# A change to a kernel

A Trainium2 kernel in Tile. Each change is traced through the code before it is run; then its result is given, and at the end why.

## The inputs

From the reference program:

~~~python
D_MODEL = 2048
BATCH = 1
SEQ = 256
DEPTH = 2
N_MIXERS = 2
N_META = 16
FNET_GROUPS = 8
SSD_EXPAND = 2
D_INNER = SSD_EXPAND * D_MODEL
SSD_HEAD_DIM = 64
SSD_HEADS = D_INNER // SSD_HEAD_DIM
SSD_GROUPS = 8
SSD_STATE = 128
CONV_WIDTH = 5
CHUNK = 256
GN = SSD_GROUPS * SSD_STATE
CONV_DIM = D_INNER + 2 * GN
D_IN_PROJ = D_INNER + CONV_DIM + 2 * SSD_HEADS
D_FF = (((8 * D_MODEL + 2) // 3 + 255) // 256) * 256
N_FNET = (DEPTH + 1) // 2
N_SSD = DEPTH // 2
EPS = 1e-6
kernel_name = "hybrid_fnet_ssd_meta_encoder"
_drawn_inputs = setup_inputs
def setup_inputs(seed: int = 0) -> dict:
    key = jax.random.key(seed)
    ks = jax.random.split(key, 18)
    f32 = jnp.float32
    nrm = lambda k, shape, s: jax.random.normal(k, shape, f32) * s
    dt0 = jnp.exp(jax.random.uniform(ks[9], (N_SSD, 2, SSD_HEADS), f32, math.log(1e-3), math.log(1e-1)))
    return {
        "x": nrm(ks[0], (BATCH, SEQ, D_MODEL), 1.0),
        "meta_tokens": nrm(ks[1], (N_META, D_MODEL), 1.0),
        "norm_mix_w": 1.0 + nrm(ks[2], (DEPTH, D_MODEL), 0.02),
        "norm_ffn_w": 1.0 + nrm(ks[3], (DEPTH, D_MODEL), 0.02),
        "norm_final_w": 1.0 + nrm(ks[4], (D_MODEL,), 0.02),
        "fnet_w_out": nrm(ks[5], (N_FNET, D_MODEL, D_MODEL), D_MODEL ** -0.5),
        "ssd_w_in": nrm(ks[6], (N_SSD, D_MODEL, D_IN_PROJ), D_MODEL ** -0.5),
        "ssd_conv_w": nrm(ks[7], (N_SSD, CONV_WIDTH, CONV_DIM), CONV_WIDTH ** -0.5),
        "ssd_conv_b": nrm(ks[8], (N_SSD, CONV_DIM), 0.01),
        "ssd_dt_bias": dt0 + jnp.log(-jnp.expm1(-dt0)),
        "ssd_a_log": jnp.log(jax.random.uniform(ks[10], (N_SSD, 2, SSD_HEADS), f32, 1.0, 16.0)),
        "ssd_d": 1.0 + nrm(ks[11], (N_SSD, SSD_HEADS), 0.02),
        "ssd_norm_w": 1.0 + nrm(ks[12], (N_SSD, D_INNER), 0.02),
        "ssd_w_out": nrm(ks[13], (N_SSD, D_INNER, D_MODEL), D_INNER ** -0.5),
        "ffn_w_gate": nrm(ks[14], (DEPTH, D_MODEL, D_FF), D_MODEL ** -0.5),
        "ffn_w_up": nrm(ks[15], (DEPTH, D_MODEL, D_FF), D_MODEL ** -0.5),
        "ffn_w_down": nrm(ks[16], (DEPTH, D_FF, D_MODEL), D_FF ** -0.5),
    }
def setup_inputs(seed=0):
    import zlib
    import numpy as np
    out = dict(_drawn_inputs(seed))
    spreads = {}
    factors = {'norm_ffn_w': 3.086,
     'norm_final_w': 2.862,
     'ssd_conv_b': 5.805,
     'ssd_d': 8.0,
     'ssd_norm_w': 4.537}
    for name, (base, spread) in spreads.items():
        noise = np.random.default_rng([zlib.crc32(name.encode()), seed]).standard_normal(out[name].shape)
        drawn = base * np.exp(spread * noise) if base else spread * noise
        out[name] = __import__('jax').numpy.asarray(drawn.astype(out[name].dtype))
    for name, factor in factors.items():
        out[name] = (out[name] * factor).astype(out[name].dtype)
    return out
~~~

## The kernel

This version passes the check below. Parts that the changes do not touch are left out, as marked.

~~~python
from contextlib import ExitStack
import numpy as np
import concourse.bacc as bacc
import concourse.bass as bass
import concourse.tile as tile
from concourse import mybir
from concourse._compat import with_exitstack
from concourse.bass_utils import run_bass_kernel_spmd
F32 = mybir.dt.float32
F32R = mybir.dt.float32r
I32 = mybir.dt.int32
AF = mybir.ActivationFunctionType
ALU = mybir.AluOpType
PSUM = bass.MemoryType.PSUM
DRAM = bass.MemoryType.DRAM
P = 128
D = 2048
NB = D // P
NM = 16
KM = 64 + NM
S = 256
L = NM + S
FG = 8
FD = D // FG
NK = L // 2 + 1
DI = 4096
HD = 64
H = 64
G = 8
HG = H // G
NST = 128
DFF = 5632
NF = DFF // P
EPS = 1e-6
CA = (NM, NM + P)
CB = (NM + P, L)
XC, BC, CC = 0, DI, DI + G * NST
NRAW, NSP = 3, 4
RUN = 1024
LINE = 128
LP = 320
HC = 8
NEG = -1.0e30
@with_exitstack
def encoder(ctx: ExitStack, tc: tile.TileContext, I, out):
    nc = tc.nc
    V, SC, GP, PE = nc.vector, nc.scalar, nc.gpsimd, nc.tensor
    const = ctx.enter_context(tc.tile_pool(name="const", bufs=1))
    wpool = ctx.enter_context(tc.tile_pool(name="wpool", bufs=1))
    npool = ctx.enter_context(tc.tile_pool(name="npool", bufs=1))
    pmm = ctx.enter_context(tc.tile_pool(name="pmm", bufs=4, space=PSUM))
    ptp = ctx.enter_context(tc.tile_pool(name="ptp", bufs=4, space=PSUM))
    dram = ctx.enter_context(tc.tile_pool(name="dram", bufs=1, space=DRAM))
    def mmtile():
        return pmm.tile([P, 512], F32, tag="mm", name="mm")
    def tptile():
        return ptp.tile([P, 512], F32, tag="tp", name="tp")
    const.tile([P, LINE - 32], F32, name="pad")
    hT = const.tile([P, NB, L], F32, name="hT")
    g2 = const.tile([P, 2 * NB * LP], F32R, name="g2")
# ... lines 61 to 63 left out
    ident = const.tile([P, P], F32, name="ident")
    ones = const.tile([P, P], F32, name="ones")
    cols = const.tile([P, 4 * P], F32, name="cols")
    def col(i):
        return cols[:, i : i + 1]
    def wmix(i, b):
        return col(i * NB + b)
    def wffn(i, b):
        return col(32 + i * NB + b)
    def weights(src, k0, nk, c0, ncol, place=16, first=None):
        w = wpool.tile([P, nk, ncol], F32, tag="w", name="w", bufs=NRAW)
        k1 = RUN // ncol
        nc.sync.dma_start(w.rearrange("p (u k) c -> p u (k c)", k=k1),
                          src[k0 // k1 : (k0 + nk) // k1, c0 // ncol].rearrange("u p x -> p u x"))
        parts = []
        n = min(nk, RUN // ncol)
        for k in range(0, nk, n):
            ks = slice(k, k + n)
            at, gap = (place if first is None or k else first), 0
            if place is None:
                at, gap = 16 * ((k0 + k) % 4), 16
            wh, wl = (wpool.tile([P, RUN + LINE // 2], F32R, tag=t, name=t, bufs=NSP)[:, at : at + n * (gap + ncol)]
                      .rearrange("p (k c) -> p k c", c=gap + ncol)[:, :, gap:] for t in ("wh", "wl"))
            with tc.high_priority(offset=70):
                SC.copy(wh, w[:, ks, :])
                V.tensor_tensor(out=wl, in0=w[:, ks, :], in1=wh.bitcast(F32), op=ALU.subtract)
            parts.append((wh, wl))
        return parts
    def mm3(ps, lhs, rhs, start, stop):
        PE.matmul(ps, lhs[0], rhs[0], start=start, stop=False)
        PE.matmul(ps, lhs[0], rhs[1], start=False, stop=False)
        PE.matmul(ps, lhs[1], rhs[0], start=False, stop=stop)
    def wsl(u, k, c0=0, n=P):
        each = u[0][0].shape[1]
        return tuple(x[:, k % each, c0 : c0 + n] for x in u[k // each])
    gh1, gl1 = (x.rearrange("p b t -> p (b t)")[:, : NB * S].rearrange("p (b t) -> p b t", t=S) for x in (gh, gl))
    def gsl(k, a, b=L, wide=False):
        if wide:
            return ghw[:, k, a:b], glw[:, k, a:b]
        if (a, b) == (NM, L):
            return gh1[:, k, :], gl1[:, k, :]
        return gh[:, k, a:b], gl[:, k, a:b]
    def gemm_in(src, c0, lo, wide=False, turn=False):
        n = L - lo
        place = 48 if n == S else 16 if wide or n < L else None
        pss = [mmtile(), mmtile()]
        for k0 in (0, 8):
            u = weights(src, k0, 8, c0, 256, place, 0 if turn and k0 == 0 else None)
            for k in range(8):
                for j in range(2):
                    mm3(pss[j][:, :n], wsl(u, k, j * P), gsl(k0 + k, lo, L, wide), k0 + k == 0, k0 + k == NB - 1)
        return pss
    def rsqrt(pool, x, n, tag):
        yi = pool.tile([P, n], I32, tag=tag + "i", name=tag + "i")
        t = pool.tile([P, n], F32, tag=tag + "t", name=tag + "t")
        y = pool.tile([P, n], F32, tag=tag + "y", name=tag + "y")
        V.tensor_scalar(out=yi, in0=x.bitcast(I32), scalar1=1, scalar2=None, op0=ALU.logical_shift_right)
        V.tensor_scalar(out=y.bitcast(I32), in0=yi, scalar1=-1.0, scalar2=float(0x5F3759DF),
                        op0=ALU.mult, op1=ALU.add)
        for it in range(3):
            V.tensor_tensor(out=t, in0=y, in1=y, op=ALU.mult)
            V.scalar_tensor_tensor(out=t, in0=t, scalar=-0.5, in1=x, op0=ALU.mult, op1=ALU.mult)
            V.scalar_tensor_tensor(out=y, in0=t, scalar=1.5, in1=y, op0=ALU.add, op1=ALU.mult)
        return y
    rbc = npool.tile([P, L], F32, name="rbc")
    ssq = npool.tile([P, L], F32, name="ssq")
    npool.tile([P, L], F32, tag="sq", name="sq", bufs=1)
    npool.tile([P, L], I32, tag="nyi", name="nyi")
    npool.tile([P, LINE // 2], F32, name="pad2")
    def norm_block(b, wcol, lo, wide=False):
        high, low = gsl(b, lo, L, wide)
        SC.activation(high, hT[:, b, lo:], AF.Identity, bias=0.0, scale=wcol)
        V.scalar_tensor_tensor(out=low, in0=hT[:, b, lo:], scalar=wcol,
                               in1=high.bitcast(F32), op0=ALU.mult, op1=ALU.subtract)
        if b == 0:
            SC.activation(ssq[:, lo:], hT[:, b, lo:], AF.Square)
        else:
            sq = npool.tile([P, L], F32, tag="sq", name="sq", bufs=1)
            SC.activation(sq[:, lo:], hT[:, b, lo:], AF.Square)
            GP.tensor_tensor(out=ssq[:, lo:], in0=ssq[:, lo:], in1=sq[:, lo:], op=ALU.add)
    def norm_scale(lo):
        ps = tptile()
        PE.matmul(ps[:, : L - lo], ones, ssq[:, lo:], start=True, stop=True)
        x = npool.tile([P, L], F32, tag="sq", name="nx", bufs=1)
        V.tensor_scalar(out=x[:, lo:], in0=ps[:, : L - lo], scalar1=1.0 / D, scalar2=EPS,
                        op0=ALU.mult, op1=ALU.add)
        yi = npool.tile([P, L], I32, tag="nyi", name="nyi")
        t = npool.tile([P, L], F32, tag="nyi", name="nt")
        y = rbc
        V.tensor_scalar(out=yi[:, lo:], in0=x[:, lo:].bitcast(I32), scalar1=1, scalar2=None,
                        op0=ALU.logical_shift_right)
        V.tensor_scalar(out=y[:, lo:].bitcast(I32), in0=yi[:, lo:], scalar1=-1.0, scalar2=float(0x5F3759DF),
                        op0=ALU.mult, op1=ALU.add)
# ... lines 157 to 162 left out
    with ExitStack() as fx:
        early = fx.enter_context(tc.tile_pool(name="early", bufs=1))
        x = early.tile([P, 2, D], F32, name="x")
        xm = early.tile([KM, D], F32, name="xm")
        feat = early.tile([P, 2, 2, FD], F32, name="feat")
        rows = early.tile([P, 4, P], F32, name="rows")
        xm3 = early.tile([KM, D], F32R, name="xm3")
        fth = early.tile([P, 2, 2, FD], F32R, name="fth")
        ftl = early.tile([P, 2, 2, FD], F32R, name="ftl")
        fh = early.tile([P, NB, L], F32R, name="fh")
        fl = early.tile([P, NB, L], F32R, name="fl")
        tok = (ssq, npool.tile([P, L], F32, tag="sq", name="tok1", bufs=1))
        tokM = rbc[:KM]
        tm3 = spare[:KM, :L]
        th = early.tile([P, 2, L], F32R, name="th")
        tl = early.tile([P, 2, L], F32R, name="tl")
        xh = fh.rearrange("p b t -> p (b t)")[:, : 2 * D].rearrange("p (c d) -> p c d", c=2)
        xl = fl.rearrange("p b t -> p (b t)")[:, : 2 * D].rearrange("p (c d) -> p c d", c=2)
        xin = I["x"][0]
        GP.memset(xm, 0.0)
        V.memset(ones, 1.0)
        SC.dma_start(ident, I["c_ident"])
        for q in range(4):
            nc.sync.dma_start(x[:, 0, q * 512 : (q + 1) * 512], xin[0:P, q * 512 : (q + 1) * 512])
        for i in range(3):
            nc.sync.dma_start(xm[32 * i : 32 * i + NM, :], I["meta_tokens"])
        for q in range(4):
            nc.sync.dma_start(x[:, 1, q * 512 : (q + 1) * 512], xin[P : 2 * P, q * 512 : (q + 1) * 512])
        nc.sync.dma_start(rows, I["vectors"].rearrange("(i r) p -> r i p", r=P))
        for c in range(2):
            nc.sync.dma_start(tok[c], I["c_tok"][:, c])
        nc.sync.dma_start(tokM, I["c_tokm"])
        nc.sync.dma_start(feat, I["c_feat"])
        def high(c, qs):
            SC.copy(xh[:, c, qs], x[:, c, qs])
            GP.tensor_tensor(out=xl[:, c, qs], in0=x[:, c, qs], in1=xh[:, c, qs].bitcast(F32), op=ALU.subtract)
        def highM(qs):
            SC.copy(xm3[:, qs], xm[:, qs])
            GP.tensor_tensor(out=xm3[64:KM, qs], in0=xm[64:KM, qs], in1=xm3[64:KM, qs].bitcast(F32), op=ALU.subtract)
        def transposes(c, q):
            ps = tptile()
            for j in range(4):
                b = 4 * q + j
                PE.transpose(ps[:, j * P : (j + 1) * P], x[:, c, b * P : (b + 1) * P], ident)
            return ps
        def residual(c, q, ps):
            lo = (CA, CB)[c][0]
            SC.copy(hT[:, 4 * q : 4 * q + 4, lo : lo + P], ps.rearrange("p (b t) -> p b t", t=P))
        quarters = [slice(q * 512, (q + 1) * 512) for q in range(4)]
        ms3 = early.tile([P, 3], F32, name="ms3")
        bst = early.tile([P, 2, 4, 6], F32, name="bst")
        mv = early.tile([P, 2, 2], F32, name="mv")
        ssm = early.tile([P, 1], F32, name="ssm")
        V.memset(ms3, 1.0)
        def mean_square(c):
            V.bn_aggr(out=mv[:, c, :], in_=bst[:, c])
            V.scalar_tensor_tensor(out=ms3[:, c : c + 1], in0=mv[:, c, 0:1], scalar=mv[:, c, 0:1],
                                   in1=mv[:, c, 1:2], op0=ALU.mult, op1=ALU.add)
        def table(c, r):
            SC.activation(th[:, c, :], tok[c], AF.Identity, bias=0.0, scale=r)
            V.scalar_tensor_tensor(out=tl[:, c, :], in0=tok[c], scalar=r, in1=th[:, c, :].bitcast(F32),
                                   op0=ALU.mult, op1=ALU.subtract)
        with tc.manual_schedule():
            pss = []
            for q, qs in enumerate(quarters):
                V.bn_stats(out=bst[:, 0, q, :], in_=x[:, 0, qs])
                pss.append(transposes(0, q))
                high(0, qs)
            mean_square(0)
            V.tensor_scalar(out=ms3[:, 0:1], in0=ms3[:, 0:1], scalar1=EPS, scalar2=None, op0=ALU.add)
            rA = rsqrt(early, ms3[:, 0:1], 1, "rA")
            residual(0, 0, pss[0])
            residual(0, 1, pss[1])
            SC.activation(gl.rearrange("p b t -> p (b t)")[:KM, :D], xm, AF.Square, accum_out=ssm[:KM])
            residual(0, 2, pss[2])
            residual(0, 3, pss[3])
            ps = mmtile()
            for b in range(NB):
                PE.transpose(ps[:, b * NM : (b + 1) * NM], xm[:NM, b * P : (b + 1) * P], ident[:NM, :NM])
            SC.copy(hT[:, :, 0:NM], ps[:, : NB * NM].rearrange("p (b t) -> p b t", t=NM))
            pss = []
            for q, qs in enumerate(quarters):
                V.bn_stats(out=bst[:, 1, q, :], in_=x[:, 1, qs])
                pss.append(transposes(1, q))
            high(1, quarters[0])
            residual(1, 0, pss[0])
            residual(1, 1, pss[1])
            ps = mmtile()
            for i in range(4):
                PE.transpose(ps[:, i * P : (i + 1) * P], rows[:, i, :], ident)
            mean_square(1)
            V.tensor_scalar(out=ms3[:KM, 2:3], in0=ssm[:KM], scalar1=1.0 / D, scalar2=None, op0=ALU.mult)
            V.tensor_scalar(out=ms3[:, 1:3], in0=ms3[:, 1:3], scalar1=EPS, scalar2=None, op0=ALU.add)
            table(0, rA)
            rB = rsqrt(early, ms3[:, 1:3], 2, "rB")
            highM(quarters[0])
            SC.copy(cols, ps)
            residual(1, 2, pss[2])
            residual(1, 3, pss[3])
            table(1, rB[:, 0:1])
            SC.activation(tm3, tokM, AF.Identity, bias=0.0, scale=rB[:KM, 1:2])
            V.scalar_tensor_tensor(out=tm3[32 : 32 + NM, :], in0=tokM[32 : 32 + NM, :],
                                   scalar=rB[32 : 32 + NM, 1:2], in1=tm3[32 : 32 + NM, :].bitcast(F32),
                                   op0=ALU.mult, op1=ALU.subtract)
            high(1, quarters[1])
            highM(quarters[1])
            for b0, nb in ((0, 8), (8, 4), (12, 4)):
                bl = range(b0, b0 + nb)
                pss = [mmtile() if b % 2 else tptile() for b in bl]
                for c in range(2):
                    for b, ps in zip(bl, pss):
                        bs = slice(b * P, (b + 1) * P)
                        mm3(ps[:, :L], (xh[:, c, bs], xl[:, c, bs]), (th[:, c, :], tl[:, c, :]), c == 0, False)
                        if c == 1:
                            PE.matmul(ps[:, :L], xm3[:, bs], tm3, start=False, stop=True)
                for b, ps in zip(bl, pss):
                    if b in (0, 4):
                        high(1, quarters[b // 4 + 2])
                        highM(quarters[b // 4 + 2])
                    if b == 8:
                        SC.copy(fth, feat)
                        V.tensor_tensor(out=ftl, in0=feat, in1=fth.bitcast(F32), op=ALU.subtract)
                    SC.activation(gh[:, b, :], ps[:, :L], AF.Identity, bias=0.0, scale=wmix(0, b))
                    V.scalar_tensor_tensor(out=gl[:, b, :], in0=ps[:, :L], scalar=wmix(0, b),
                                           in1=gh[:, b, :].bitcast(F32), op0=ALU.mult, op1=ALU.subtract)
        vh4 = gh.rearrange("p (u b) k -> p u b k", b=2)
        vl4 = gl.rearrange("p (u b) k -> p u b k", b=2)
        fh4 = fh.rearrange("p (u b) t -> p u b t", b=2)
        fl4 = fl.rearrange("p (u b) t -> p u b t", b=2)
        for g0, ng in ((0, 3), (3, 3), (6, 2)):
            gs = slice(g0, g0 + ng)
            for j in range(2):
                js = slice(j * P, (j + 1) * P)
                pa, pb = mmtile(), mmtile()
                for i, (pi, ks) in enumerate(((pa, slice(0, NK + 1)), (pb, slice(NK - 1, L)))):
                    for kb in range(2):
                        mm3(pi[:, : ng * (ks.stop - ks.start)], (fth[:, i, kb, js], ftl[:, i, kb, js]),
                            (vh4[:, gs, kb, ks], vl4[:, gs, kb, ks]), kb == 0, kb == 1)
                room = x[:, j, :]
                sb = room[:, : ng * (NK - 2)].rearrange("p (u k) -> p u k", k=NK - 2)
                f = room[:, 512 : 512 + ng * L].rearrange("p (u t) -> p u t", t=L)
                pav = pa[:, : ng * (NK + 1)].rearrange("p (u k) -> p u k", k=NK + 1)
                SC.copy(sb, pb[:, : ng * (NK - 1)].rearrange("p (u k) -> p u k", k=NK - 1)[:, :, 1:])
                SC.copy(f[:, :, 0 : NK : NK - 1], pav[:, :, 0 : NK : NK - 1])
                V.tensor_tensor(out=f[:, :, 1 : NK - 1], in0=pav[:, :, 1 : NK - 1], in1=sb, op=ALU.subtract)
                V.tensor_tensor(out=f[:, :, L - 1 : NK - 1 : -1], in0=pav[:, :, 1 : NK - 1], in1=sb, op=ALU.add)
                SC.copy(fh4[:, gs, j, :], f)
                V.tensor_tensor(out=fl4[:, gs, j, :], in0=f, in1=fh4[:, gs, j, :].bitcast(F32), op=ALU.subtract)
        for mp in range(NB // 2):
            pss = [mmtile(), mmtile()]
            for k0 in (0, 8):
                u = weights(I["fnet_w_out"], k0, 8, mp * 256, 256, None)
                for k in range(8):
                    for j in range(2):
                        mm3(pss[j][:, :L], wsl(u, k, j * P), (fh[:, k0 + k, :], fl[:, k0 + k, :]),
                            k0 + k == 0, k0 + k == NB - 1)
            for j in range(2):
                m = 2 * mp + j
                V.tensor_tensor(out=hT[:, m, :], in0=pss[j][:, :L], in1=hT[:, m, :], op=ALU.add)
                norm_block(m, wffn(0, m), 0, True)
    def swiglu(layer, lo, tmp, pieces, down):
        n = L - lo
        wg, wu = I["ffn_w_gate"][layer], I["ffn_w_up"][layer]
        pending, f0 = None, 0
        for nf in pieces:
            hh = tmp.tile([P, HC, n + -n % 64], F32R, tag="hh", name="hh", bufs=2)[:, :, :n]
            hl = tmp.tile([P, HC, n + -n % 64], F32R, tag="hl", name="hl", bufs=2)[:, :, :n]
            for fp in range(nf // 2):
                c0 = (f0 + 2 * fp) * P
                s2 = []
                gate = gemm_in(wg, c0, lo, lo == 0, lo > 0 and fp == 0)
                if c0 == 0:
                    norm_scale(lo)
                for ps in gate:
                    t1 = tmp.tile([P, n], F32, tag="t1", name="t1", bufs=2)
                    V.tensor_tensor(out=t1, in0=ps[:, :n], in1=rbc[:, lo:], op=ALU.mult)
                    s1 = tmp.tile([P, n], F32, tag="s1", name="s1", bufs=3)
                    SC.activation(s1, t1, AF.Silu)
                    GP.tensor_tensor(out=s1, in0=s1, in1=rbc[:, lo:], op=ALU.mult)
                    s2.append(s1)
                for j, ps in enumerate(gemm_in(wu, c0, lo, lo == 0, lo > 0 and c0 == 0)):
                    f = 2 * fp + j
                    t2 = tmp.tile([P, n], F32, tag="t2", name="t2", bufs=2)
                    V.tensor_tensor(out=t2, in0=ps[:, :n], in1=s2[j], op=ALU.mult)
                    SC.copy(hh[:, f, :], t2)
                    GP.tensor_tensor(out=hl[:, f, :], in0=t2, in1=hh[:, f, :].bitcast(F32), op=ALU.subtract)
            if pending is not None:
                down(*pending)
            pending = (f0, nf, hh, hl)
            f0 += nf
        down(*pending)
    with ExitStack() as fx:
        tmp = fx.enter_context(tc.tile_pool(name="ffn0", bufs=1))
        def down0(f0, nf, hh, hl):
            for mp in range(NB // 2):
                pss = [mmtile(), mmtile()]
                u = weights(I["w_down0"], f0, nf, mp * 256, 256)
                for k in range(nf):
                    for j in range(2):
                        mm3(pss[j][:, :L], wsl(u, k, j * P), (hh[:, k, :], hl[:, k, :]), k == 0, k == nf - 1)
                for j in range(2):
                    m = 2 * mp + j
                    V.tensor_tensor(out=hT[:, m, :], in0=pss[j][:, :L], in1=hT[:, m, :], op=ALU.add)
                    if f0 + nf == NF:
                        norm_block(m, wmix(1, m), 0)
        swiglu(0, 0, tmp, (4, 8, 8, 8, 8, 8), down0)
    with ExitStack() as fx:
        sc0 = fx.enter_context(tc.tile_pool(name="ssdc", bufs=1))
        w_out = I["ssd_w_out"]
        tm = sc0.tile([P, 5, P], F32, name="tm")
        tmM = sc0.tile([NM, H], F32, name="tmM")
        decA = sc0.tile([P, H], F32, name="decA")
        dsk = sc0.tile([P, H], F32, name="dsk")
        rtok = sc0.tile([P, 2 + 2 * 8], F32, name="rtok")[:, 0:2]
        scr = dram.tile([P, 2 * P], F32, name="scr")
        GP.dma_start(dsk, I["ssd_d"][0].partition_broadcast(P))
        sp = fx.enter_context(tc.tile_pool(name="ssd", bufs=1))
        so = fx.enter_context(tc.tile_pool(name="ssdo", bufs=1))
        def heads(ap, n=P):
            return ap.unsqueeze(2).broadcast_to([n, HG, HD])
        def byhead(ap):
            return ap.rearrange("p (e d) -> p e d", d=HD)
        def pbtile():
            return sp.tile([P, HG * P], F32, tag="pb", name="pb", bufs=4)
        sched = {}
        clock = [0]
        def later(n, fn):
            sched.setdefault(clock[0] + n, []).append(fn)
        def slot_done():
            for fn in sched.pop(clock[0], []):
                fn()
            clock[0] += 1
        def step_sizes():
            u = weights(I["w_dt"], 0, NB, 0, P)
            ps = mmtile()
            for k in range(NB):
                mm3(ps[:, :L], wsl(u, k), gsl(k, 0), k == 0, k == NB - 1)
            norm_scale(0)
            pr = tptile()
            PE.matmul(pr[:, 0:1], ssq[:, CA[0] : CA[1]], ones[:, 0:1], start=True, stop=True)
            PE.matmul(pr[:, 1:2], ssq[:, CB[0] : CB[1]], ones[:, 0:1], start=True, stop=True)
            mst = sc0.tile([P, 2], F32, name="mst")
            V.tensor_scalar(out=mst, in0=pr[:, 0:2], scalar1=1.0 / D, scalar2=EPS, op0=ALU.mult, op1=ALU.add)
# ... lines 406 to 411 left out
            acol = sc0.tile([P, 1], F32, name="acol")
            SC.activation(acol, col(65), AF.Exp)
            V.scalar_tensor_tensor(out=t, in0=v, scalar=-1.0, in1=v, op0=ALU.mult, op1=ALU.max)
            SC.activation(t, t, AF.Exp, scale=-1.0)
            V.tensor_scalar(out=q, in0=t, scalar1=2.0, scalar2=None, op0=ALU.add)
            V.reciprocal(q, q)
# ... lines 418 to 427 left out
            SC.activation(ld, dt, AF.Ln)
            for a, b in ((0, NM), CA, CB):
                V.tensor_tensor_scan(out=incl[:, a:b], data0=ones[:, : b - a], data1=dA[:, a:b], initial=0.0,
                                     op0=ALU.mult, op1=ALU.add)
# ... lines 432 to 466 left out
        def conv(ps, blk, lo, dst):
            n = L - lo
            u = so.tile([P, L], F32, tag="cu", name="cu", bufs=2)
            V.tensor_tensor(out=u[:, :n], in0=ps[:, :n], in1=rbc[:, lo:], op=ALU.mult)
            a = so.tile([P, L], F32, tag="ca", name="ca", bufs=2)
            def w(j):
                return col(114 + j * 48 + blk)
            SC.activation(a[:, :n], u[:, :n], AF.Identity, bias=col(66 + blk), scale=w(2))
            for j, (o0, o1, i0) in ((0, (2, n, 0)), (1, (1, n, 0)), (3, (0, n - 1, 1)), (4, (0, n - 2, 2))):
                V.scalar_tensor_tensor(out=a[:, o0:o1], in0=u[:, i0 : i0 + o1 - o0], scalar=w(j),
                                       in1=a[:, o0:o1], op0=ALU.mult, op1=ALU.add)
            SC.activation(dst, a[:, :n], AF.Silu)
        def to_tokens(src, dst, dstM):
            ps = tptile()
            PE.transpose(ps[:, 0:P], src[:, CA[0] : CA[1]], ident)
            PE.transpose(ps[:, P : 2 * P], src[:, CB[0] : CB[1]], ident)
            PE.transpose(ps[:NM, 2 * P : 3 * P], src[:, 0:NM], ident)
            SC.copy(dst, ps[:, : 2 * P].rearrange("p (c d) -> p c d", d=P))
            SC.copy(dstM, ps[:NM, 2 * P : 3 * P])
        def out_group(gi, q, yh, yl):
            u = weights(w_out, gi * 4, 4, q * 512, 512, 48, None if q % 2 else 0)
            for jp in range(2):
                pss = [mmtile(), mmtile()]
                for k in range(4):
                    for j in range(2):
                        mm3(pss[j][:, :S], wsl(u, k, (2 * jp + j) * P), (yh[k], yl[k]), k == 0, k == 3)
                for j, ps in enumerate(pss):
                    m = 4 * q + 2 * jp + j
                    V.tensor_tensor(out=hT[:, m, NM:], in0=ps[:, :S], in1=hT[:, m, NM:], op=ALU.add)
                    if gi == G - 1:
                        norm_block(m, wffn(1, m), NM)
        def group_rest(gi, cT, btok, btokM, xt, xtM, zs, cb):
# ... lines 499 to 502 left out
            def kernels(c):
                for d in range(2):
                    pb = pbs[gi, c, d]
                    o, sgn = ((fo, 1.0), (bo, -1.0))[d]
                    for e in range(HG):
                        SC.activation(pb[:, e, :], pb[:, e, :], AF.Exp, bias=tm[:, c, o + e : o + e + 1], scale=sgn)
                k = pbs[gi, c, 0]
                V.tensor_tensor(out=k, in0=k, in1=pbs[gi, c, 1], op=ALU.add)
                V.tensor_tensor(out=k, in0=k, in1=cb[:, c, :].unsqueeze(1).broadcast_to([P, HG, P]),
                                op=ALU.mult)
                kern[c] = k
            xw = sp.tile([P, 2, 512], F32, tag="xw", name="xw", bufs=1)
            xwM = xtM
            st = sp.tile([P, 3, 512], F32, tag="st", name="st", bufs=1)
            def weigh():
                GP.tensor_tensor(out=byhead(xw[:, 0, :]), in0=byhead(xt[:, 0, :]),
                                 in1=heads(tm[:, 2, fo : fo + HG]), op=ALU.mult)
                GP.tensor_tensor(out=byhead(xw[:, 1, :]), in0=byhead(xt[:, 1, :]),
                                 in1=heads(tm[:, 3, bo : bo + HG]), op=ALU.mult)
                GP.tensor_tensor(out=byhead(xwM), in0=byhead(xtM), in1=heads(tmM[:, fo : fo + HG], NM), op=ALU.mult)
            def states():
                ps = tptile()
                PE.matmul(ps, btM, xwM, start=True, stop=True)
                SC.copy(st[:, 0, :], ps)
                ps = tptile()
                PE.matmul(ps, bt[:, 0, :], xw[:, 0, :], start=True, stop=True)
                GP.tensor_tensor(out=byhead(st[:, 1, :]), in0=byhead(st[:, 0, :]),
                                 in1=heads(decA[:, fo : fo + HG]), op=ALU.mult)
                V.tensor_tensor(out=st[:, 1, :], in0=ps, in1=st[:, 1, :], op=ALU.add)
                ps = tptile()
                PE.matmul(ps, bt[:, 1, :], xw[:, 1, :], start=True, stop=True)
                SC.copy(st[:, 2, :], ps)
            sums = so.tile([P, 2], F32, tag="sums", name="sums", bufs=2)
            gated = []
            def mix(c):
                if c == 0:
                    gated.append(sp.tile([P, 2, 512], F32, tag="yg", name="yg", bufs=1))
# ... lines 540 to 543 left out
                V.tensor_tensor(out=byhead(yc), in0=byhead(po),
                                in1=heads(tm[:, 4 if c == 0 else 3, fo : fo + HG]), op=ALU.mult)
                xd = sp.tile([P, 512], F32, tag="xd", name="xd", bufs=1)
                GP.tensor_tensor(out=byhead(xd), in0=byhead(xt[:, c, :]),
                                 in1=heads(dsk[:, fo : fo + HG]), op=ALU.mult)
                if c == 0:
                    po = tptile()
                    PE.matmul(po, ct[:, cs], st[:, 2, :], start=True, stop=True)
                    yb = sp.tile([P, 512], F32, tag="yb", name="yb", bufs=1)
                    V.tensor_tensor(out=byhead(yb), in0=byhead(po),
                                    in1=heads(tm[:, 2, bo : bo + HG]), op=ALU.mult)
                    GP.tensor_tensor(out=xd, in0=xd, in1=yb, op=ALU.add)
                V.tensor_tensor(out=yc, in0=yc, in1=xd, op=ALU.add)
                py = tptile()
                for e in range(HG):
                    PE.matmul(py[:, e * HD : (e + 1) * HD], kern[c][:, e, :],
                              xt[:, c, e * HD : (e + 1) * HD], start=True, stop=True)
                V.tensor_tensor(out=yc, in0=py, in1=yc, op=ALU.add)
                V.tensor_tensor(out=yc, in0=yc, in1=zs[:, c, :], op=ALU.mult)
                sqj = sp.tile([P, 512], F32, tag="yb", name="sqj", bufs=1)
                SC.activation(sqj, yc, AF.Square, accum_out=sums[:, c : c + 1])
            if gj == 0:
                yl2 = sp.tile([P, 2, S], F32R, tag="yl2", name="yl2", bufs=1)
                room = [spare[:, j * S : (j + 1) * S] for j in range(6)] + [yl2[:, j, :] for j in range(2)]
            else:
                y8 = sp.tile([P, 8, S], F32R, tag="y8", name="y8", bufs=1)
                room = [y8[:, j, :] for j in range(8)]
            yh, yl = room[:4], room[4:]
            def norm():
                V.tensor_scalar(out=sums, in0=sums, scalar1=1.0 / 512, scalar2=EPS, op0=ALU.mult, op1=ALU.add)
                rg = rsqrt(so, sums, 2, "rg")
                later(1, lambda: back(rg))
            def back(rg):
                dg = sp.tile([P, 2, P], F32, tag="dg", name="dg", bufs=1)
                V.tensor_tensor(out=dg, in0=ident.unsqueeze(1).broadcast_to([P, 2, P]),
                                in1=rg.unsqueeze(2).broadcast_to([P, 2, P]), op=ALU.mult)
                for c in range(2):
                    ps = tptile()
                    for j in range(4):
                        PE.matmul(ps[:, j * P : (j + 1) * P], gated[0][:, c, j * P : (j + 1) * P], dg[:, c, :],
                                  start=True, stop=True)
                    for j in range(4):
                        pj, wj = ps[:, j * P : (j + 1) * P], col(354 + 4 * gi + j)
                        yhj = yh[j][:, c * P : (c + 1) * P]
                        SC.activation(yhj, pj, AF.Identity, bias=0.0, scale=wj)
                        V.scalar_tensor_tensor(out=yl[j][:, c * P : (c + 1) * P], in0=pj, scalar=wj,
                                               in1=yhj.bitcast(F32), op0=ALU.mult, op1=ALU.subtract)
            drop(gi)
            weigh()
# ... lines 593 to 601 left out
        def decays(gi):
            for c in range(2):
                for d in range(2):
                    pb = pbtile().rearrange("p (e l) -> p e l", l=P)
                    GP.dma_start(pb, scr[d * H + gi * HG : d * H + (gi + 1) * HG, c * P : (c + 1) * P]
                                 .partition_broadcast(P))
                    pbs[gi, c, d] = pb
        def drop(gi):
            for c in range(2):
                for d in range(2):
                    pb = pbs[gi, c, d]
                    sgn = 1 if d == 0 else -1
                    GP.affine_select(out=pb, in_=pb, pattern=[[0, HG], [sgn, P]], compare_op=ALU.is_ge,
                                     fill=sgn * NEG, base=0, channel_multiplier=-sgn)
        step_sizes()
# ... lines 617 to 619 left out
        for gi in range(G):
            if gi % 2 == 0:
                bT = so.tile([P, 2, L], F32, tag="bT", name="bT", bufs=2)
                cT = so.tile([P, 2, S + 2], F32, tag="cT", name="cT", bufs=1)
                btok = sp.tile([P, 2, 2, P], F32, tag="btok", name="btok", bufs=2)
                btokM = sp.tile([NM, 2, P], F32, tag="btokM", name="btokM", bufs=2)
                for j, ps in enumerate(gemm_in(I["w_xbc"], BC + gi * P, 0)):
                    conv(ps, 32 + gi + j, 0, bT[:, j, :])
                    later(1, lambda j=j, bT=bT, btok=btok, btokM=btokM:
                          to_tokens(bT[:, j, :], btok[:, j], btokM[:, j, :]))
                slot_done()
                for j, ps in enumerate(gemm_in(I["w_xbc"], CC + gi * P, NM - 2)):
                    conv(ps, 40 + gi + j, NM - 2, cT[:, j, :])
                slot_done()
            xt = sp.tile([P, 2, 512], F32, tag="xt", name="xt", bufs=2)
            xtM = sp.tile([NM, 512], F32, tag="xtM", name="xtM", bufs=1)
            cb = sp.tile([P, 2, P], F32, tag="cb", name="cb", bufs=1)
            def source_target(gj=gi % 2, cb=cb, bT=bT, cT=cT):
                ps = tptile()
                for c, (a, b) in enumerate((CA, CB)):
                    PE.matmul(ps[:, c * P : (c + 1) * P], bT[:, gj, a:b], cT[:, gj, 2 + c * P : 2 + (c + 1) * P],
                              start=True, stop=True)
                SC.copy(cb, ps[:, : 2 * P].rearrange("p (c l) -> p c l", l=P))
            later(1, source_target)
            for h2 in range(2):
                for j, ps in enumerate(gemm_in(I["w_xbc"], XC + gi * 512 + h2 * 256, 0)):
                    bj = 2 * h2 + j
                    xs = so.tile([P, L], F32, tag="xs", name="xs", bufs=4)
# ... lines 648 to 651 left out
            zs = sp.tile([P, 2, 512], F32, tag="zs", name="zs", bufs=1)
            pz = [mmtile(), mmtile()]
            for k in range(NB):
                if k % 4 == 0:
                    u = weights(I["w_z"], k, 4, gi * 512, 512, None)
                for c, (a, b) in enumerate((CA, CB)):
                    mm3(pz[c], gsl(k, a, b), wsl(u, k % 4, 0, 512), k == 0, k == NB - 1)
            for c in range(2):
                SC.activation(zs[:, c, :], pz[c], AF.Silu, scale=rtok[:, c : c + 1])
            rest = (gi, cT, btok, btokM, xt, xtM, zs, cb)
            later(0, lambda rest=rest: outs.__setitem__(rest[0], group_rest(*rest)))
            slot_done()
            for go in (gi - 2, gi - 1) if gi == G - 1 else (gi - 2,):
                if go >= 0:
                    for h2 in range(2):
                        for q in (2 * h2, 2 * h2 + 1):
                            out_group(go, q, *outs[go])
                            if go == G - 2 and h2 == 1:
                                slot_done()
                        if not (go == G - 2 and h2 == 1):
                            slot_done()
        while sched:
            slot_done()
        for q in range(4):
            out_group(G - 1, q, *outs[G - 1])
    with ExitStack() as fx:
        tmp = fx.enter_context(tc.tile_pool(name="ffn1", bufs=1))
        htok = tmp.tile([P, 2, D], F32, name="htok")
        fw = tmp.tile([P, D], F32, name="fw")
        GP.dma_start(fw, I["norm_final_w"].partition_broadcast(P))
        sqj = tmp.tile([P, 512], F32, name="fsq")
        small = tmp.tile([P, LINE], F32, name="fsmall")
        sums = small[:, 0:8].rearrange("p (c q) -> p c q", c=2)
        ms = small[:, 8:10]
        def down1(f0, nf, hh, hl):
            if f0 == 0:
                for q in range(4):
                    for c, (a, b) in enumerate((CA, CB)):
                        ps = tptile()
                        for j in range(4):
                            PE.transpose(ps[:, j * P : (j + 1) * P], hT[:, 4 * q + j, a:b], ident)
                        SC.copy(htok[:, c, q * 512 : (q + 1) * 512], ps)
            last = f0 + nf == NF
            def add(c, q, pd):
                hc = htok[:, c, q * 512 : (q + 1) * 512]
                V.tensor_tensor(out=hc, in0=pd, in1=hc, op=ALU.add)
                if last:
                    SC.activation(sqj, hc, AF.Square, accum_out=sums[:, c, q : q + 1])
                    if c == 0:
                        V.tensor_tensor(out=hc, in0=hc, in1=fw[:, q * 512 : (q + 1) * 512], op=ALU.mult)
            def product(c, q, us, pd, ks):
                ts = slice(c * P, (c + 1) * P)
                for k in ks:
                    mm3(pd, (hh[:, k, ts], hl[:, k, ts]), wsl(us[k // 4], k % 4, 0, 512), k == 0, k == nf - 1)
            def units(q):
                return [weights(I["w_down1"], f0 + k0, min(4, nf), q * 512, 512, 0) for k0 in range(0, nf, 4)]
            if not last:
                for q in range(4):
                    us = units(q)
                    pds = [mmtile(), mmtile()]
                    for k in range(nf):
                        for c in range(2):
                            product(c, q, us, pds[c], (k,))
                    for c in range(2):
                        add(c, q, pds[c])
                return
            us = [units(q) for q in range(4)]
            for c in range(2):
                for q in range(4):
                    pd = mmtile()
                    product(c, q, us[q], pd, range(nf))
                    add(c, q, pd)
                final_norm(c)
        def final_norm(c):
            mc = ms[:, c : c + 1]
            V.tensor_reduce(out=mc, in_=sums[:, c, :], op=ALU.add, axis=mybir.AxisListType.X)
            V.tensor_scalar(out=mc, in0=mc, scalar1=1.0 / D, scalar2=EPS, op0=ALU.mult, op1=ALU.add)
            rf = rsqrt(tmp, mc, 1, f"rf{c}")
            for q in range(4):
                qs = slice(q * 512, (q + 1) * 512)
                hc = htok[:, c, qs]
                if c == 1:
                    V.scalar_tensor_tensor(out=hc, in0=hc, scalar=rf, in1=fw[:, qs], op0=ALU.mult, op1=ALU.mult)
                else:
                    SC.activation(hc, hc, AF.Identity, bias=0.0, scale=rf)
                nc.sync.dma_start(out[0, c * P : (c + 1) * P, qs], hc)
        swiglu(1, NM, tmp, (8, 8, 8, 8, 8, 2, 2), down1)
def tables():
    t = np.arange(L)[:, None]
    k = np.arange(NK)[None, :]
    th = 2 * np.pi * ((t * k) % L) / L
    s = 1.0 / np.sqrt(L * FD)
    tk = np.concatenate([np.cos(th), np.sin(th[:, 1 : NK - 1])], 1) * s
    tok = tk[NM:].reshape(2, P, L).transpose(1, 0, 2)
    tokm = np.zeros((KM, L))
    for i in range(3):
        tokm[32 * i : 32 * i + NM] = tk[:NM]
    d = np.arange(FD)
    ph = 2 * np.pi * ((d[:, None] * d[None, :]) % FD) / FD
    feat = np.stack([np.cos(ph), np.sin(ph)], 0).reshape(2, 2, P, FD).transpose(2, 0, 1, 3)
    c = {"c_ident": np.eye(P), "c_tok": tok, "c_tokm": tokm, "c_feat": feat}
    return {n: np.ascontiguousarray(a, dtype=np.float32) for n, a in c.items()}
_PLAIN = ["x", "meta_tokens", "norm_final_w", "ssd_d"]
_VECTORS = ["norm_mix_w", "norm_ffn_w", "ssd_dt_bias", "ssd_a_log", "ssd_conv_b", "ssd_conv_w", "ssd_norm_w"]
def blocks(w, ncol):
    k = RUN // ncol
    m = w.reshape(*w.shape[:-2], w.shape[-2] // (k * P), k, P, w.shape[-1] // ncol, ncol)
    m = np.moveaxis(m, (-2, -3, -4), (-4, -3, -2))
    return np.ascontiguousarray(m).reshape(*m.shape[:-2], RUN)
# ... lines 761 to 777 left out
def kernel(**inputs):
    arrays = arrays_of(inputs)
    nc = bacc.Bacc("TRN2", target_bir_lowering=False, num_devices=1)
    I = {n: nc.dram_tensor(n, a.shape, mybir.dt.from_np(a.dtype), kind="ExternalInput").ap()
         for n, a in arrays.items()}
    out = nc.dram_tensor("out", (1, S, D), F32, kind="ExternalOutput").ap()
    with tile.TileContext(nc) as tc:
        encoder(tc, I, out)
    r = run_bass_kernel_spmd(nc, [arrays], core_ids=[0])
    return r.results[0]["out"]
~~~

## The check

Each version is built for the chip and then run in the instruction-level simulator with its race detector on. The run must end, and the outputs must be finite and agree with the reference within bounds. A version can fail by a data race, a semaphore race, a deadlock, NaN or inf, wrong values, a read of memory that it has not written, or a refusal by the build. The simulator fills memory that was never written with NaN and refuses most reads of bytes that still belong to an earlier tile. Tile gives a tile its slot at its first write; tiles of one tag take their slots in the order in which the code first writes them, while other ready work may be reordered; a deadlock over slots is found when the kernel is built.

## Change 1, to the kernel above

~~~diff
--- before.py
+++ after.py
@@ -231,50 +231,50 @@
             mean_square(0)
             V.tensor_scalar(out=ms3[:, 0:1], in0=ms3[:, 0:1], scalar1=EPS, scalar2=None, op0=ALU.add)
             rA = rsqrt(early, ms3[:, 0:1], 1, "rA")
-            residual(0, 0, pss[0])
-            residual(0, 1, pss[1])
+            for q in range(3):
+                residual(0, q, pss[q])
             SC.activation(gl.rearrange("p b t -> p (b t)")[:KM, :D], xm, AF.Square, accum_out=ssm[:KM])
-            residual(0, 2, pss[2])
+            psm = mmtile()
+            for b in range(NB):
+                PE.transpose(psm[:, b * NM : (b + 1) * NM], xm[:NM, b * P : (b + 1) * P], ident[:NM, :NM])
+            V.bn_stats(out=bst[:, 1, 0, :], in_=x[:, 1, quarters[0]])
+            table(0, rA)
+            high(1, quarters[0])
             residual(0, 3, pss[3])
-            ps = mmtile()
-            for b in range(NB):
-                PE.transpose(ps[:, b * NM : (b + 1) * NM], xm[:NM, b * P : (b + 1) * P], ident[:NM, :NM])
-            SC.copy(hT[:, :, 0:NM], ps[:, : NB * NM].rearrange("p (b t) -> p b t", t=NM))
-            pss = []
-            for q, qs in enumerate(quarters):
-                V.bn_stats(out=bst[:, 1, q, :], in_=x[:, 1, qs])
-                pss.append(transposes(1, q))
-            high(1, quarters[0])
-            residual(1, 0, pss[0])
-            residual(1, 1, pss[1])
-            ps = mmtile()
-            for i in range(4):
-                PE.transpose(ps[:, i * P : (i + 1) * P], rows[:, i, :], ident)
+            SC.copy(hT[:, :, 0:NM], psm[:, : NB * NM].rearrange("p (b t) -> p b t", t=NM))
+            highM(quarters[0])
+            for q in range(1, 4):
+                V.bn_stats(out=bst[:, 1, q, :], in_=x[:, 1, quarters[q]])
             mean_square(1)
             V.tensor_scalar(out=ms3[:KM, 2:3], in0=ssm[:KM], scalar1=1.0 / D, scalar2=None, op0=ALU.mult)
             V.tensor_scalar(out=ms3[:, 1:3], in0=ms3[:, 1:3], scalar1=EPS, scalar2=None, op0=ALU.add)
-            table(0, rA)
             rB = rsqrt(early, ms3[:, 1:3], 2, "rB")
-            highM(quarters[0])
-            SC.copy(cols, ps)
-            residual(1, 2, pss[2])
-            residual(1, 3, pss[3])
-            table(1, rB[:, 0:1])
-            SC.activation(tm3, tokM, AF.Identity, bias=0.0, scale=rB[:KM, 1:2])
-            V.scalar_tensor_tensor(out=tm3[32 : 32 + NM, :], in0=tokM[32 : 32 + NM, :],
-                                   scalar=rB[32 : 32 + NM, 1:2], in1=tm3[32 : 32 + NM, :].bitcast(F32),
-                                   op0=ALU.mult, op1=ALU.subtract)
-            high(1, quarters[1])
-            highM(quarters[1])
             for b0, nb in ((0, 8), (8, 4), (12, 4)):
                 bl = range(b0, b0 + nb)
-                pss = [mmtile() if b % 2 else tptile() for b in bl]
+                pss = []
                 for c in range(2):
-                    for b, ps in zip(bl, pss):
+                    for b in bl:
                         bs = slice(b * P, (b + 1) * P)
+                        if c == 0:
+                            if b == 7:
+                                psr = tptile()
+                                for i in range(4):
+                                    PE.transpose(psr[:, i * P : (i + 1) * P], rows[:, i, :], ident)
+                                SC.copy(cols, psr)
+                                high(1, quarters[1])
+                                highM(quarters[1])
+                            pss.append(mmtile() if b % 2 else tptile())
+                        ps = pss[b - b0]
                         mm3(ps[:, :L], (xh[:, c, bs], xl[:, c, bs]), (th[:, c, :], tl[:, c, :]), c == 0, False)
                         if c == 1:
                             PE.matmul(ps[:, :L], xm3[:, bs], tm3, start=False, stop=True)
+                    if (b0, c) == (0, 0):
+                        table(1, rB[:, 0:1])
+                        SC.activation(tm3, tokM, AF.Identity, bias=0.0, scale=rB[:KM, 1:2])
+                        V.scalar_tensor_tensor(out=tm3[32 : 32 + NM, :], in0=tokM[32 : 32 + NM, :],
+                                               scalar=rB[32 : 32 + NM, 1:2],
+                                               in1=tm3[32 : 32 + NM, :].bitcast(F32),
+                                               op0=ALU.mult, op1=ALU.subtract)
                 for b, ps in zip(bl, pss):
                     if b in (0, 4):
                         high(1, quarters[b // 4 + 2])
@@ -285,6 +285,9 @@
                     SC.activation(gh[:, b, :], ps[:, :L], AF.Identity, bias=0.0, scale=wmix(0, b))
                     V.scalar_tensor_tensor(out=gl[:, b, :], in0=ps[:, :L], scalar=wmix(0, b),
                                            in1=gh[:, b, :].bitcast(F32), op0=ALU.mult, op1=ALU.subtract)
+                if b0:
+                    for q in (b0 // 4 * 2 - 4, b0 // 4 * 2 - 3):
+                        residual(1, q, transposes(1, q))
         vh4 = gh.rearrange("p (u b) k -> p u b k", b=2)
         vl4 = gl.rearrange("p (u b) k -> p u b k", b=2)
         fh4 = fh.rearrange("p (u b) t -> p u b t", b=2)
@@ -681,8 +684,9 @@
         GP.dma_start(fw, I["norm_final_w"].partition_broadcast(P))
         sqj = tmp.tile([P, 512], F32, name="fsq")
         small = tmp.tile([P, LINE], F32, name="fsmall")
-        sums = small[:, 0:8].rearrange("p (c q) -> p c q", c=2)
-        ms = small[:, 8:10]
+        sums = small[:, 0:10].rearrange("p (c q) -> p c q", c=2)
+        ms = small[:, 10:12]
+        V.memset(sums[:, 0, 4:5], 0.0)
         def down1(f0, nf, hh, hl):
             if f0 == 0:
                 for q in range(4):
@@ -692,17 +696,20 @@
                             PE.transpose(ps[:, j * P : (j + 1) * P], hT[:, 4 * q + j, a:b], ident)
                         SC.copy(htok[:, c, q * 512 : (q + 1) * 512], ps)
             last = f0 + nf == NF
-            def add(c, q, pd):
-                hc = htok[:, c, q * 512 : (q + 1) * 512]
-                V.tensor_tensor(out=hc, in0=pd, in1=hc, op=ALU.add)
+            def add(c, q, pd, n0=0, n=512):
+                hc = htok[:, c, q * 512 + n0 : q * 512 + n0 + n]
+                V.tensor_tensor(out=hc, in0=pd[:, :n], in1=hc, op=ALU.add)
                 if last:
-                    SC.activation(sqj, hc, AF.Square, accum_out=sums[:, c, q : q + 1])
+                    i = q + (n0 > 0)
+                    SC.activation(sqj[:, :n], hc, AF.Square, accum_out=sums[:, c, i : i + 1])
                     if c == 0:
                         V.tensor_tensor(out=hc, in0=hc, in1=fw[:, q * 512 : (q + 1) * 512], op=ALU.mult)
-            def product(c, q, us, pd, ks):
+                    elif q < 2:
+                        GP.tensor_tensor(out=hc, in0=hc, in1=fw[:, q * 512 : (q + 1) * 512], op=ALU.mult)
+            def product(c, q, us, pd, ks, n0=0, n=512):
                 ts = slice(c * P, (c + 1) * P)
                 for k in ks:
-                    mm3(pd, (hh[:, k, ts], hl[:, k, ts]), wsl(us[k // 4], k % 4, 0, 512), k == 0, k == nf - 1)
+                    mm3(pd[:, :n], (hh[:, k, ts], hl[:, k, ts]), wsl(us[k // 4], k % 4, n0, n), k == 0, k == nf - 1)
             def units(q):
                 return [weights(I["w_down1"], f0 + k0, min(4, nf), q * 512, 512, 0) for k0 in range(0, nf, 4)]
             if not last:
@@ -718,23 +725,24 @@
             us = [units(q) for q in range(4)]
             for c in range(2):
                 for q in range(4):
-                    pd = mmtile()
-                    product(c, q, us[q], pd, range(nf))
-                    add(c, q, pd)
+                    for n0, n in ((0, 256), (256, 256)) if (c, q) == (1, 3) else ((0, 512),):
+                        pd = mmtile()
+                        product(c, q, us[q], pd, range(nf), n0, n)
+                        add(c, q, pd, n0, n)
                 final_norm(c)
         def final_norm(c):
             mc = ms[:, c : c + 1]
             V.tensor_reduce(out=mc, in_=sums[:, c, :], op=ALU.add, axis=mybir.AxisListType.X)
             V.tensor_scalar(out=mc, in0=mc, scalar1=1.0 / D, scalar2=EPS, op0=ALU.mult, op1=ALU.add)
             rf = rsqrt(tmp, mc, 1, f"rf{c}")
-            for q in range(4):
+            for q in (0, 2, 1, 3):
                 qs = slice(q * 512, (q + 1) * 512)
                 hc = htok[:, c, qs]
-                if c == 1:
+                if c == 1 and q >= 2:
                     V.scalar_tensor_tensor(out=hc, in0=hc, scalar=rf, in1=fw[:, qs], op0=ALU.mult, op1=ALU.mult)
                 else:
                     SC.activation(hc, hc, AF.Identity, bias=0.0, scale=rf)
-                nc.sync.dma_start(out[0, c * P : (c + 1) * P, qs], hc)
+                (SC if (c, q) == (1, 1) else nc.sync).dma_start(out[0, c * P : (c + 1) * P, qs], hc)
         swiglu(1, NM, tmp, (8, 8, 8, 8, 8, 2, 2), down1)
 def tables():
     t = np.arange(L)[:, None]
~~~

### Trace

1. The diff, hunk by hunk.
 - Prologue order: `residual(0, q, pss[q])` runs for q = 0..2, and `residual(0, 3, ...)` comes later. The meta transposes go to `psm` (tag "mm"). `table(0, rA)`, `high(1, quarters[0])` and `highM(quarters[0])` come earlier.
 - The four early `transposes(1, q)` calls (tag "tp") and their residuals leave this place.
 - Token product: `pss` is filled tile by tile inside the c == 0 pass. At b == 7 a new `psr = tptile()` receives the `rows` transposes and `SC.copy(cols, psr)` empties it. `table(1, ...)` and `tm3` move to after the first c == 0 pass.
 - After the groups with b0 = 8 and 12: `residual(1, q, transposes(1, q))`.
 - Last block: `sums` grows to columns 0:10, `ms` is 10:12, and a memset covers `sums[:, 0, 4:5]`.
 - `add` and `product` take `n0, n`, and GP multiplies by `fw` for c = 1, q < 2.
 - The last product is split into two 256-column halves. The final loop order is 0, 2, 1, 3, with one DMA issued from SC.

2. First residuals. `transposes(0, q)` takes four "tp" tiles, and `ptp` has `bufs=4`, so all four slots are used. The residuals for q = 0, 1, 2 empty three, and `residual(0, 3, pss[3])` empties the fourth after `high(1, quarters[0])`. Nothing between asks for another "tp" tile, because `psm` is "mm". That part flows.

3. `psm` in "mm". It is the first tile of that tag. Sixteen transposes write columns 0..255, and `SC.copy(hT[:, :, 0:NM], psm[:, : NB * NM]...)` reads exactly those. The slot is released by that copy, which waits on nothing later.

4. Who writes `cols`, `th`, `tm3` and `xm3` before they are read? `th[:, 0]` and `tl[:, 0]` come from `table(0, rA)`, ahead of the product. `th[:, 1]` and `tm3` are written after the first c == 0 pass, and of the matmuls only those of c == 1 read them. `xh[:, 1]` quarter 1 and `xm3` quarter 1 are written at b == 7, before any c == 1 trip. Quarters 2 and 3 come in the first evacuation loop at b = 0 and 4, before group (8, 4). `cols` is written from `psr` and first read by `wmix(0, b)` in the evacuation. As data order this is complete.

5. Slots in group (0, 8), trip by trip, with c = 0. The expression is `mmtile() if b % 2 else tptile()`.
 - b = 0: "tp" tile 5, in the slot freed by `residual(0, 0)`.
 - b = 1: "mm" tile 2.
 - b = 2: "tp" tile 6. b = 3: "mm" tile 3.
 - b = 4: "tp" tile 7. b = 5: "mm" tile 4.
 - b = 6: "tp" tile 8, in the slot freed by `residual(0, 3)`.
 - b = 7: first `psr = tptile()`, "tp" tile 9; afterwards "mm" tile 5, which can reuse the slot of `psm`.
 After b = 6 the four "tp" slots hold the partial sums of blocks 0, 2, 4 and 6.

6. Question: can one of those four slots be free when the first `rows` transpose writes `psr`? A slot is released after the last accessor of its tile. For block 0 the accessors are the c == 0 matmuls, the c == 1 matmuls with `PE.matmul(ps[:, :L], xm3[:, bs], tm3, start=False, stop=True)`, then `SC.activation(gh[:, b, :], ps[:, :L], AF.Identity, bias=0.0, scale=wmix(0, b))` and the V instruction that writes `gl`. All are written after `psr`. Blocks 2, 4 and 6 have the same list.

7. Question: could a different order still let block 0 finish first, for instance the c == 1 matmuls ahead of the `rows` transposes? `manual_schedule` encloses this block, and the code writes them later. Even with matmuls moved, the reader of block 0 needs `wmix(0, 0)`, which is `col(0)` of `cols`. The only writer of `cols` printed is `SC.copy(cols, psr)`, and it reads `psr`. So `psr` needs a slot, the slot needs the activation on block 0, 2, 4 or 6, every such activation needs `cols`, and `cols` needs `psr`. The cycle does not depend on engine order.

8. Is there spare PSUM? The pools hold 4 + 4 tiles of [128, 512] fp32, each 2 KiB per partition. The Trainium skill's PSUM page gives 8 banks of 2 KiB per partition, so all banks are pooled. The replaced code put these transposes in an `mmtile()` when no block sum was held, and wrote its copy to `cols` before the product loop. That separation is gone here.

9. Later transposes. `b0 // 4 * 2 - 4` gives q = 0, 1 for b0 = 8 and q = 2, 3 for b0 = 12. Each tile is emptied directly by its residual, after the group's sums were read. `x[:, 1]` is overwritten as `room` only afterwards.

10. Final block. `sums` is [128, 2, 5]; c = 0 writes columns 0..3 and the memset writes column 4. For c = 1, `i = q + (n0 > 0)` gives 0, 1, 2, 3, 4, so for each c all five values are written before its `tensor_reduce`. `ms` at 10:12 does not overlap. The halves use `wsl(..., n0, n)` and `hc` shifted by `n0`, and both agree.

11. `fw` for c = 1: q = 0, 1 are multiplied on GP after the Square and then scaled by `rf` on SC; q = 2, 3 use the combined V instruction. Each quarter gets `fw` once. The GP operands `hc` and `fw` are in SBUF, so the skill's rule that GpSimd cannot access PSUM is kept. The DMA from SC is a plain store.

12. Weighing. The last block and the moved residuals close. The ninth "tp" tile cannot get a slot on any schedule, since its four holders all wait for `cols`, which is made from it. Slot deadlocks are found when the kernel is built, so this is met before any value is computed. The forecast is a deadlock over PSUM slots of tag "tp" at `psr`.

Verdict before the run: it deadlocks (chance of passing: 3 in 100).

### Result

The version deadlocked.

~~~text
DeadlockException: Deadlock detected!
Tile tp_252 (needed by I-253, InstMatmult from kernel.py::262) is waiting for a slot of tag 'tp' (without tag= or offset=, a tile's tag is its name) of pool 'ptp' (bufs=4); all of that tag's slots are held by tp_224, tp_232, tp_240, tp_248.
Tile wh_685 (needed by I-687, InstTensorCopy from kernel.py::88) is waiting for a slot of tag 'wh' (without tag= or offset=, a tile's tag is its name) of pool 'wpool' (bufs=4); all of that tag's slots are held by wh_557, wh_561, wh_615, wh_619.
Tile w_871 (needed by I-872, InstDMACopy from kernel.py::76) is waiting for a slot of tag 'w' (without tag= or offset=, a tile's tag is its name) of pool 'wpool' (bufs=3); all of that tag's slots are held by w_683, w_741, w_813.
If the tiles on a line above must be live at the same time, raise bufs= for their tag or give some of them another tag.
  line 792, in kernel: with tile.TileContext(nc) as tc:
~~~

## Trying a fix

Steps 5 to 7 found this. `tp_252` is `psr`, and its holders `tp_224`, `tp_232`, `tp_240` and `tp_248` are blocks 0, 2, 4 and 6, which cannot be emptied before `cols` exists. The waits of `wh_685` and `w_871` lie downstream. The repair must give `psr` a slot free of block sums.

~~~diff
--- before.py
+++ after.py
@@ -258,5 +258,5 @@
                         if c == 0:
                             if b == 7:
-                                psr = tptile()
+                                psr = mmtile()
                                 for i in range(4):
                                     PE.transpose(psr[:, i * P : (i + 1) * P], rows[:, i, :], ident)
~~~

Before `psr`, tag "mm" holds `psm` and blocks 1, 3 and 5, four tiles in four slots. `psr` takes the slot of `psm`, freed by the copy into `hT`; block 7 then takes the slot of `psr`, freed by `SC.copy(cols, psr)`. Neither copy needs a block sum, and both precede `table(1, ...)` on SC. Tag "tp" keeps four blocks. The remaining risk is a second fault hidden in the moved residuals or the split last product, whose counts agree. Chance of passing: 90 in 100.

The patched version passed the check.

The pass confirms that moving `psr` to tag "mm" removes the cycle, and that no second fault stopped the check; the patched version was not run on a chip. The patch cures the fault and keeps the late `rows` transposes. It gives up a little freedom: `psr` waits for the copy out of `psm`, and block 7's "mm" tile for `SC.copy(cols, psr)`. Moving `psr` with its `rows` transposes and the copy to `cols` ahead of block 6's first matmul should also break the cycle with the tag left "tp": only blocks 0, 2 and 4 then hold slots, and block 6 can take the slot that the copy frees. Moving the `tptile()` call alone would not, because a tile gets its slot at its first write. Neither was run.

## Why change 1 failed

A slot is released after the last accessor of its tile, so when every slot of a tag is taken, at least one holder's last accessor must be able to run without what the new tile produces. The rule comes from the code (`bufs=4`) and the message. Before the change, the tile from which `cols` is filled took its slot before any block sum was held, so no holder that it could have to wait for had a reader that needs `cols`. In the patched version the copy that frees the slot for `psr` reads `psm` alone.

On a chip. The build stops while the instructions are being ordered, so no program exists and nothing reaches a chip.

The trace in hindsight. The forecast was right. One sentence is false: step 6 says of block 0's accessors that all are written after `psr`, but its c == 0 matmuls are written before it; only the c == 1 matmuls, the activation and the `gl` instruction come after, and these are what keep the slot. Steps 5 to 7 decided it: the recount of the "tp" tiles, and the question whether another order could help, closed with `wmix(0, 0)` reading `col(0)`. Step 10's ten columns and step 9's q = 0, 1 and 2, 3 recount correctly. The patched version keeps those lines and passed with them, though no run tested them alone.

To carry over. When a tile request is moved, count the live tiles of its tag at that point. If they fill all `bufs` slots, check that at least one holder can be released without what the new tile produces.
